# A change to a kernel

A Trainium2 kernel in raw Bass. Each change is traced through the code before it is run; then its result is given, and at the end why.

## The inputs

From the reference program:

~~~python
D_MODEL = 1024
BATCH = 1
SEQ = 256
DEPTH = 1
N_HEADS = 16
HEAD_DIM = 64
ATTN_WIDTH = N_HEADS * HEAD_DIM
KV_LATENT = 128
IDX_HEADS = 8
IDX_DIM = 64
TOPK_MAX = 256
Q_BLOCK = 128
RNN_WIDTH = 1024
RNN_BLOCKS = 16
RNN_BLOCK_DIM = RNN_WIDTH // RNN_BLOCKS
CONV_WIDTH = 4
LRU_C = 8.0
NORM_EPS = 1e-6
SPLITS = (ATTN_WIDTH, KV_LATENT, IDX_HEADS * IDX_DIM, IDX_DIM, IDX_HEADS, ATTN_WIDTH, RNN_WIDTH, RNN_WIDTH, 2 * D_MODEL)
IN_WIDTH = sum(SPLITS)
ROPE_THETA = 500000.0
MLA_HEADS = 8
MLA_NOPE = 64
MLA_ROPE = 32
MLA_V = 64
KV_LORA = 4 * MLA_V
Q_LORA = 3 * KV_LORA
ATTN_Q_BLOCK = 128
MOBA_HEADS = 8
MOBA_HD = 64
MOBA_ROT = MOBA_HD // 4
MOBA_BLOCK = 256
MOBA_TOPK = 3
MOBA_Q_CHUNK = 32
N_GROUPS = 4
EXPERTS_PER_GROUP = 8
N_EXPERTS = N_GROUPS * EXPERTS_PER_GROUP
EXPERT_TOPK = 2
EXPERT_FF = 256
EXPERT_BLOCK = 256
IN_WIDTH_2 = sum(IN_SPLITS)
_drawn_inputs = setup_inputs
def setup_inputs(seed=0):
    out = dict(first_inputs(seed))
    for name, value in second_inputs(seed + 1).items():
        if name != "x":
            out[name + "_2"] = value
    return out
def setup_inputs(seed=0):
    import zlib
    import numpy as np
    out = dict(_drawn_inputs(seed))
    spreads = {}
    factors = {'b_merge': 8.0,
     'kv_norm_gain': 8.0,
     'idx_ln_bias': 3.736,
     'conv_b': 2.815,
     'b_rg_a': 30.679,
     'b_rg_x': 8.0,
     'attn_norm_2': 7.525,
     'q_norm_2': 8.0,
     'kv_norm_2': 6.637,
     'b_router_group_2': 64.0,
     'final_norm_2': 21.599,
     'ffn_norm_2': 8.0,
     'b_router_expert_2': 21.76}
    for name, (base, spread) in spreads.items():
        noise = np.random.default_rng([zlib.crc32(name.encode()), seed]).standard_normal(out[name].shape)
        drawn = base * np.exp(spread * noise) if base else spread * noise
        out[name] = jnp.asarray(drawn.astype(out[name].dtype))
    for name, factor in factors.items():
        out[name] = (out[name] * factor).astype(out[name].dtype)
    return out
~~~

## The kernel

This version passes the check below. Parts that the changes do not touch are left out, as marked.

~~~python
import numpy as np
import concourse.bass as bass
from concourse import mybir
from contextlib import ExitStack
F32 = mybir.dt.float32
F32R = mybir.dt.float32r
I32 = mybir.dt.int32
U32 = mybir.dt.uint32
ACT = mybir.ActivationFunctionType
ALU = mybir.AluOpType
AX = mybir.AxisListType
P = 128
# ... lines 13 to 25 left out
ROPE, MROT = 32, 16
# ... lines 27 to 85 left out
def build(nc, x_t, vecs, consts, w_rg, w_uk, w_uv, w_kr, w_router, w_dense, w_expert, final_row, out):
    ctx = ExitStack()
    with ctx:
        def sb(name, shape, dt=F32):
            return ctx.enter_context(nc.sbuf_tensor(name, shape, dt))
        def sem(name):
            return ctx.enter_context(nc.semaphore(name))
# ... lines 93 to 188 left out
        def xe_block(g, half, couple):
            n = xe_at[g][half, couple]
# ... lines 191 to 211 left out
        D0, D1, L0, L1, TB, QB, OB, UB = [ctx.enter_context(nc.psum_tensor(n, [P, 512], F32))
                                          for n in ("D0", "D1", "L0", "L1", "TB", "QB", "OB", "UB")]
        DB, LB = [D0, D1], [L0, L1]
        ACC = [[D0, D1], [TB, UB]]
        IB = [L0, L1, TB, OB]
        CB = [QB, UB, L0, L1]
        ss2, rinv1, rinv2, inv_raw = TB[:, 0:T], TB[:, T:2 * T], OB[:, 0:T], TB[:, 0:T]
# ... lines 219 to 256 left out
        picked, gathered, xe_ready, weighted, swt_mm, swt_ready = [sem(n) for n in (
            "slots_picked", "tokens_gathered", "tokens_staged", "slot_weights_ready", "slot_weights_transposed",
            "slot_weights_t_ready")]
        gu_done, gate_t, silu_e, act_ready, at_mm, at_ready, y_mm, ye_ready, comb = [sem(n) for n in (
# ... lines 261 to 277 left out
        def kept(eng, stage, i):
            freed(eng, FILL0[stage] + i)
        def filled(eng, stage, i):
            f = FILL0[stage] + i
# ... lines 282 to 288 left out
        def o_bank(m):
            return (UB, OB)[m % 2]
        rounding = {"engine": None, "advance": None}
        def x1_src(eng, stage):
            def src(c, w):
                kept(eng, stage, c // 2)
# ... lines 295 to 405 left out
        def _(pe):
# ... lines 407 to 417 left out
            def open_bank(stage, i):
                f = FILL0[stage] + i
# ... lines 420 to 422 left out
            def chunk(stage, c, src, kc=DC, split=None, per=2, between=None):
                bank = open_bank(stage, c // 2) if c % 2 == 0 else DB[(FILL0[stage] + c // 2) % 2]
                w = unit(UNIT0[stage] + c)
# ... lines 426 to 450 left out
            def chunk_pair(stage, src, split):
                bank = open_bank(stage, 0)
                for u, i in ((0, 0), (0, 1), (0, 2), (1, 0), (1, 1), (0, 3), (1, 2), (1, 3)):
                    w = unit(UNIT0[stage] + u)
# ... lines 455 to 514 left out
            for tt in range(NT):
                mm(QB[:, tt * IDXH:(tt + 1) * IDXH], zc[IDXD:P, 1, tt * P:(tt + 1) * P], ident[IDXD:P, IDXD:IDXD + IDXH],
                   start=(tt == 0), stop=(tt == NT - 1), skip_group_check=True)
            mm(OB[:, 0:T], C("center", P)[0:IDXD], zc[0:IDXD, 1, :], start=True, stop=True).then_inc(centered, 1)
# ... lines 519 to 527 left out
            def idx_scores(j0):
                for j in (j0, j0 + 2):
                    if j >= 4:
                        pe.wait_ge(idx_acc, j - 2)
                    for tt, (c0, n) in enumerate(((0, P), (P, T))):
                        for i in range(2):
                            lo = IDXD * i
                            last = mm(IB[(j + i) % 4][:, c0:c0 + n], qi[lo:lo + IDXD, j // 2, tt * P:(tt + 1) * P],
# ... lines 536 to 552 left out
            def values(n):
# ... lines 554 to 556 left out
                mm((OB, TB)[n % 2][:, :], cT[:, (n // 2) * P:(n // 2 + 1) * P],
# ... lines 558 to 567 left out
            def score_pair(a, q_of, k_of):
                pe.wait_ge(probs, a) if a else pe.wait_ge(gates, 8)
                for tt in range(NT):
                    c0, n = (0, P) if tt == 0 else (P, T)
                    for j in range(2):
                        last = mm(LB[j][:, c0:c0 + n], q_of(j, tt), k_of(j, n), start=True, stop=True)
# ... lines 574 to 609 left out
            def keys(m):
                if m:
                    pe.wait_ge(kk_ready, m)
                mm(QB[:, 0:T], wuk[:, m, :], cT, start=True, stop=True).then_inc(kk_mm, 1)
# ... lines 614 to 651 left out
            sum_folded(N_ATT2, QB, hT)
# ... lines 653 to 689 left out
            for k in range(DC):
                last = mm3(QB[0:2 * ROPE, 0:T], (wkr_hi, wkr), h2, np.s_[:, k, :], np.s_[:, k, :], k == 0, k == DC - 1)
# ... lines 692 to 718 left out
            def half_chunk(stage, i, src):
                bank, w = open_bank(stage, i), unit(UNIT0[stage] + i)
# ... lines 721 to 727 left out
                if todo:
                    chunk(*todo.pop(0), h2)
                else:
                    half_chunk("omoba", moba_todo.pop(0), (ob_hi, oB))
            for m in range(H2 + 1):
                a = H1 + 2 * m
                if m == H2:
                    pe.wait_ge(lo_of["ob"], 4)
                    gate_fill()
                if 0 < m < H2 // 2:
                    moba_scores(m)
                elif H2 // 2 <= m < H2:
                    h = 2 * m - H2
                    if h == 0:
                        kept(pe, "uq", 3)
                        kept(pe, "ukvk", 1)
                        kept(pe, "ukvv", 1)
                        pe.wait_ge(kr_ready, 3)
                    score_pair(a, lambda j, tt: qh[0:HD2 + ROPE, h + j, tt * P:(tt + 1) * P],
                               lambda j, n: kh[0:HD2 + ROPE, h + j, 0:n])
                if m:
                    transposes(a - 2)
                gate_fill()
                if m:
                    transposes(a - 1)
                if m < H2:
                    gate_fill()
                if m:
                    h, v = (2 * m - 2) % H2, (vb if 2 * m - 2 < H2 else vh)
                    pe.wait_ge(rooted, N_CKV2 + 1)
                    pv_pair(a - 2, lambda j, s: v[:, s, (h + j) * HD2:(h + j + 1) * HD2])
            while moba_todo:
                gate_fill()
            pe.wait_ge(lo_of["oa"], 4)
            for i in range(4):
                half_chunk("omla", i, (oa_hi, oA))
            pe.wait_ge(padz, 1)
            pe.wait_ge(s_in["wkr_wrt"], 32)
            def route(i):
                kept(pe, "out2", i)
                if i == 0:
                    pe.wait_ge(lo_of["oa"], 4)
                for c in (2 * i, 2 * i + 1):
                    for tt in range(NT):
                        mm(OB[:, tt * 64:tt * 64 + NG + NE], xT[:, c, tt * P:(tt + 1) * P], wrt[:, c, :],
                           start=(c + tt == 0), stop=(c == DC - 1), skip_group_check=True)
            def sum_tokens(*chunks):
                for c in chunks:
                    for tt in range(NT):
                        last = mm(OB[:, P + tt:P + tt + 1], x1_sq[:, c, tt * P:(tt + 1) * P], ones[:, 0:1],
                                  start=False, stop=(c == DC - 1), skip_group_check=True)
                return last
            chunk_pair("out2", (m2_hi, tg2), "m2")
            for c in range(2, 8):
                chunk("out2", c, (m2_hi, tg2))
                if c in (3, 5, 7):
                    route(c // 2 - 1)
            pe.wait_ge(folded, 3)
            sum_tokens(0)
            route(3)
            pe.wait_ge(sq, SQ0[N_FFN] + 4)
            sum_tokens(6, 7).then_inc(ssq, 1)
            pe.wait_ge(pt_ready, H1 + 2 * H2)
            for h in range(2):
                for tt in range(NT):
                    for c in range(4):
                        last = mm(ACC[tt][h][:, c * P:(c + 1) * P], xT[:, 4 * h + c, tt * P:(tt + 1) * P], ident,
                                  start=(c == 0), stop=False, skip_group_check=True)
                    last.then_inc(x2_in, 1)
            pe.wait_ge(onehot, 1)
            A = rt[:, 320:384]
            mm(QB[:, 0:2 * NE], C("before", P), A, start=True, stop=False, skip_group_check=True)
            mm(QB[:, NE:2 * NE], ones, A[:, 0:NE], start=False, stop=True, skip_group_check=True).then_inc(cnt_mm, 1)
            mm(L1[:, 0:2 * NE], ones, A, start=True, stop=True).then_inc(cnt_mm, 1)
            X, G, M, DN = L0, L1, OB, QB
# ... lines 803 to 810 stand in the diff
                        last = mm(into[:, c * P:(c + 1) * P], htok[:, tt, (c0 + c) * P:(c0 + c + 1) * P],
                                  sel[:, g % 2, tt, :], start=(tt == 0), stop=(tt == NT - 1))
                return last
            def sw_transposes(p):
                pe.wait_ge(weighted, p + 1)
                if p:
                    pe.wait_ge(at_ready, p)
                for tt in range(NT):
                    last = nc.tensor.transpose(M[:, tt * P:(tt + 1) * P], sw[:, p % 2, tt, :], ident)
                    if tt == 0:
                        last.then_inc(panel_used, 2)
                last.then_inc(swt_mm, 1)
# ... lines 823 to 830 stand in the diff
                    for m in range(2):
                        for e in range(2):
                            at_ = (2 * m + e) * WIN
                            last = mm(G[at_:at_ + WIN, 0:FF], x(4 * h + k, e), w[e][:, k, m, :],
                                      start=(h + k == 0), stop=(h * 4 + k == DC - 1))
                    if counted and (k == 1 or k == 3 and h == 0):
                        last.then_inc(panel_used, 2)
                return last
            def idle_products(n):
# ... lines 840 to 849 stand in the diff
                    return xe_block(p // 2, c // 4, p % 2)[:, c % 4, e * WIN:(e + 1) * WIN]
                if p + 2 >= PAIRS:
# ... lines 852 to 859 stand in the diff
                if p == 0:
                    sw_transposes(0)
            def act_transposes(p):
                b = p % 2
                for k in range(2):
                    last = nc.tensor.transpose(M[:, k * P:(k + 1) * P], th[:, b, FF + k * P:FF + (k + 1) * P], ident)
                return last
            def down(p, b, counted=True):
                w = [expert_panel(pe, 6 * p + 4 + h).rearrange("p (k e f) -> p k e f", e=2, k=2) for h in range(2)]
                if p + 1 == PAIRS:
                    pe.wait_ge(second_half[PANELS - 1], 16)
                for k in range(2):
                    for h in range(2):
                        for e in range(2):
                            at_ = (2 * h + e) * WIN
                            last = mm(DN[at_:at_ + WIN, :], actT[:, b, k, e * WIN:(e + 1) * WIN], w[h][:, k, e, :],
                                      start=(k == 0), stop=(k == 1))
                    if k == 0 and counted:
                        last.then_inc(panel_used, 2)
                return last
            def last_down(h):
                w = expert_panel(pe, PANELS - 2 + h).rearrange("p (k e f) -> p k e f", e=2, k=2)
                for k in range(2):
                    if h and k:
                        pe.wait_ge(second_half[PANELS - 1], 16)
                    for q in range(2):
                        for e in range(2):
                            at_ = (2 * q + e) * WIN
                            last = mm((DN, X)[h][at_:at_ + WIN, 0:256], actT[:, (PAIRS - 1) % 2, k, e * WIN:(e + 1) * WIN],
                                      w[:, k, e, q * 256:(q + 1) * 256], start=(k == 0), stop=(k == 1))
                last.then_inc(y_mm, 1)
            def last_combine(h):
                pe.wait_ge(ye_ready, PAIRS + h)
                for turn in range(2):
                    if turn:
                        pe.wait_ge(half_added, 2 * h + 2)
                    for tt in range(NT):
                        q = (tt + turn) % 2
                        rows = slice(2 * WIN * q, 2 * WIN * (q + 1))
                        mm(ACC[tt][h][:, q * 256:(q + 1) * 256], swT[(PAIRS - 1) % 2][rows, tt * P:(tt + 1) * P],
                           ye[rows, (PAIRS - 1) % 2, h * 256:(h + 1) * 256],
                           start=False, stop=True, skip_group_check=True).then_inc(x2_ready if turn else half_added, 1)
            def add_experts(b, tt, release=0):
                for h in range(2):
                    rows = slice(2 * WIN * h, 2 * WIN * (h + 1))
                    last = mm(ACC[tt][h][:, :], swT[b][rows, tt * P:(tt + 1) * P], ye[rows, b, :],
                              start=False, stop=False, skip_group_check=True)
                    if release and h == 0:
                        last.then_inc(panel_used, release)
                return last
            def combine(p):
                pe.wait_ge(ye_ready, p + 1)
                pe.wait_ge(swt_ready, p + 1)
# ... lines 913 to 919 stand in the diff
            with pe.If(uncrowded):
                for p in range(PAIRS):
                    gate_up(p)
                    if 0 < p < PAIRS - 1:
                        combine(p - 1)
                    if p // 2 + 1 < GROUPS:
                        gather(p // 2 + 1, p % 2)
                    if p + 1 == PAIRS:
                        idle_products(2)
                    pe.wait_ge(act_ready, p + 1)
                    pe.wait_ge(swt_ready, p + 1)
                    act_transposes(p).then_inc(at_mm, 1)
                    pe.wait_ge(at_ready, p + 1)
                    if p:
                        pe.wait_ge(ye_ready, p)
                    if p + 1 < PAIRS:
                        down(p, p % 2).then_inc(y_mm, 1)
                        sw_transposes(p + 1)
                last_down(0)
                last_down(1)
                last_combine(0)
                last_combine(1)
            with pe.Else():
                for p in range(PAIRS):
                    with pe.Fori(0, WINDOWS) as j:
                        w = j + (p * WINDOWS + 1)
                        pe.wait_ge(picked, w + 1)
                        for c in range(DC):
                            for tt in range(NT):
                                last = mm(X[:, c * 2 * WIN:(c + 1) * 2 * WIN], htok[:, tt, c * P:(c + 1) * P],
                                          sel[:, 0, tt, 0:2 * WIN], start=(tt == 0), stop=(tt == NT - 1))
                        last.then_inc(gathered, 1)
                        pe.wait_ge(weighted, w + 1)
# ... lines 953 to 959 stand in the diff
                        pe.wait_ge(swt_ready, w)
                        act_transposes(0).then_inc(at_mm, 1)
                        pe.wait_ge(at_ready, w)
                        down(p, 0, counted=False).then_inc(y_mm, 1)
                        pe.wait_ge(ye_ready, w)
                        add_experts(0, 0)
                        add_experts(0, 1).then_inc(comb, 1)
                    pe.wait_ge(comb, (p + 1) * WINDOWS)
                    nc.tensor.transpose(M[:, 0:P], ident, ident).then_inc(panel_used, 12)
                for n in range(2 * NT):
                    nc.tensor.transpose(M[:, 0:P], ident, ident).then_inc(x2_ready, 1)
        @block.scalar
        def _(act):
            A_ = nc.scalar.activation
            taken = [0]
            def advance(n):
                while taken[0] < min(n, DENSE_UNITS):
                    j = taken[0]
                    if j == 0:
                        act.wait_ge(s_in["first_unit"], 16)
                    elif j % 2 == 0 or j == 1:
                        act.wait_ge(arrived[(j // 2) % DRING], 16 * (j // 2 // DRING + 1))
                    if j >= HI_UNITS:
                        act.wait_ge(unit_done, j - HI_UNITS + 1)
                    if j == 0:
                        A_(r32(hi_unit(0)[:, 0:UNIT // 2]), dense_unit(0)[:, 0:UNIT // 2], ACT.Copy).then_inc(first_half_ready, 1)
                    w = np.s_[:, 0 if j else UNIT // 2:width(j)]
                    A_(r32(hi_unit(j)[w]), dense_unit(j)[w], ACT.Copy).then_inc(hi_ready, 1)
                    taken[0] += 1
            rounding["engine"], rounding["advance"] = act, advance
            def round_pieces(name, full, hi, wait, pieces=4, per=2):
                for i in range(pieces):
                    wait(i)
                    A_(r32(hi[:, per * i:per * i + per, :]), full[:, per * i:per * i + per, :],
                       ACT.Copy).then_inc(hi_of[name], 1)
            def squares(n, src, dst=scr):
                nch = NORMS[n][0]
                if n and dst is scr:
                    act.wait_ge(ssq, n)
                for c in range(0, nch, 2):
                    w = min(2, nch - c)
                    A_(dst[:, c:c + w, :], src(c, w), ACT.Square).then_inc(sq, 1)
            def rootmean(n):
                act.wait_ge(ssq, n + 1)
                if n:
                    act.wait_ge(rinvd, n)
                act.wait_ge(vstep, 1)
                A_(root[:], UB[:, 0:T], ACT.Sqrt, bias=sp[:, 9, 0:1], scale=1.0 / NORMS[n][1]).then_inc(rooted, 1)
            def x_in(c, w):
                act.wait_ge(s_in["x0" if c < 4 else "x1"], 16)
                return xT[:, c:c + w, :]
            act.dma_start(xT[:, 0:4, :], x_half(0)).then_inc(s_in["x0"], 16)
            act.wait_ge(vstep, 1)
            A_(stat[:, 1, 2, 1:2], sp[:, 9, 0:1], ACT.Copy)
            act.wait_ge(s_in["vec"], 16)
            for c in range(DC):
                if c == 4:
                    advance(1)
                if c % 4 == 0:
                    act.wait_ge(s_in["x0" if c < 4 else "x1"], 16)
                A_(r32(x0_hi[:, c, :]), xT[:, c, :], ACT.Copy, scale=V("norm_gain", c)).then_inc(hi_of["x0"], 1)
            advance(2)
            squares(N_X, x_in)
            act.wait_ge(vstep, 1)
            A_(stat[:, 0, 2, 0:1], sp[:, 9, 0:1], ACT.Sqrt)
            advance(HI_UNITS)
            rootmean(N_X)
            advance(HI_UNITS + 2)
            act.wait_ge(centered, 1)
            A_(widx, QB[:, 0:2 * IDXH].rearrange("p (a b) -> p a b", a=2), ACT.Copy,
               scale=float(IDXH ** -0.5)).then_inc(widx_ready, 1)
            A_(sq1[:, 1, :], OB[:, 0:T], ACT.Square).then_inc(sq, 1)
            for i in range(4):
                if i == 2:
                    advance(HI_UNITS + 3)
# ... lines 1035 to 1074 left out
            def v1_in(n):
                act.wait_ge(v1_mm, n + 1)
                A_(v1[n // 2][:, (n % 2) * 512:(n % 2 + 1) * 512], (OB, TB)[n % 2][:, :], ACT.Copy).then_inc(v1_ready, 1)
# ... lines 1078 to 1099 left out
            def decays(c0, c1):
                for c in range(c0, c1):
# ... lines 1102 to 1107 left out
            def exps(a):
                act.wait_ge(maxed, a + 1)
                for tt in range(NT):
                    c0, n = (0, P) if tt == 0 else (P, T)
                    last = A_(LB[a % 2][:, c0:c0 + n], LB[a % 2][:, c0:c0 + n], ACT.Exp,
# ... lines 1113 to 1119 left out
            def half_tanh(f, stage, i):
                bank = filled(act, stage, i)
# ... lines 1122 to 1132 left out
            def keys_in(m):
# ... lines 1134 to 1136 left out
                A_(kk[:, m % 2, :], QB[:, 0:T], ACT.Copy).then_inc(kk_ready, 1)
# ... lines 1138 to 1185 left out
            def keep(stage, i, dst, n=2):
                bank = filled(act, stage, i)
# ... lines 1188 to 1259 left out
            A_(rt[:, 850:852], OB[:, P:P + 2], ACT.Sqrt, bias=sp[:, 9, 0:1], scale=1.0 / D).then_inc(rooted, 1)
# ... lines 1261 to 1272 left out
            X, G, M, DN = L0, L1, OB, QB
            def sw_in(p):
# ... lines 1275 to 1277 left out
                A_(swT[p % 2], M[:, 0:T], ACT.Copy).then_inc(swt_ready, 1)
            def gate_tanh(b):
                return A_(th[0:2 * WIN, b, 0:FF], G[0:2 * WIN, 0:FF], ACT.Tanh, scale=0.5)
            def act_in(b):
                return A_(actT[:, b], M[:, 0:2 * P].rearrange("p (a b) -> p a b", a=2)[:, :, 0:2 * WIN], ACT.Copy)
            def down_in(b):
                return A_(ye[:, b, :], DN[:, :], ACT.Copy)
# ... lines 1285 to 1299 left out
            with act.If(uncrowded):
                for p in range(PAIRS):
                    act.wait_ge(gu_done, p + 1)
# ... lines 1303 to 1320 left out
                for h in range(2):
                    act.wait_ge(y_mm, PAIRS + h)
                    A_(ye[:, (PAIRS - 1) % 2, h * 256:(h + 1) * 256], (DN, X)[h][:, 0:256], ACT.Copy).then_inc(ye_ready, 1)
# ... lines 1324 to 1326 left out
            with act.Else():
                for p in range(PAIRS):
                    with act.Fori(0, WINDOWS) as j:
                        w = j + (p * WINDOWS + 1)
                        act.wait_ge(swt_mm, w)
                        A_(swT[0], M[:, 0:T], ACT.Copy).then_inc(swt_ready, 1)
                        act.wait_ge(gu_done, w)
# ... lines 1334 to 1342 left out
        def _(pool):
            g = nc.gpsimd
            for n in range(DENSE_UNITS):
                pool.wait_ge(hi_ready, n + 1)
                for half in range(2):
                    cols = np.s_[:, half * width(n) // 2:(half + 1) * width(n) // 2]
# ... lines 1349 to 1352 left out
        def _(dve):
# ... lines 1354 to 1401 left out
            def scaled(stage, i, dst, scale):
                bank = filled(dve, stage, i)
# ... lines 1404 to 1412 left out
            norm(N_KIDX, lambda c: OB[:, 0:T], lambda c: kiT, "idx_ln_gain")
# ... lines 1414 to 1419 left out
            for j in range(IDXH):
# ... lines 1421 to 1423 left out
                for tt, (c0, n) in enumerate(tiles):
                    acc = score[:, c0:c0 + n]
                    last = stt(acc, IB[j % 4][:, c0:c0 + n], widx[:, tt, j:j + 1],
                               acc if j else C("causal", n, c0), ALU.mult, ALU.add)
                last.then_inc(idx_acc, 1)
            dve.wait_ge(idx_acc, IDXH)
            for tt, (c0, n) in enumerate(tiles):
                s = score[:, c0:c0 + n]
# ... lines 1432 to 1459 left out
            def bias_max(a):
# ... lines 1461 to 1470 left out
                for tt, (c0, n) in enumerate(tiles):
                    last = v.reduce_max(stat[:, a % 2, 0, tt:tt + 1], sa[:, c0:c0 + n], axis=AX.X, negate=True)
                last.then_inc(maxed, 1)
            def normalise(a):
# ... lines 1475 to 1478 left out
                for tt, (c0, n) in enumerate(tiles):
                    last = v.tensor_scalar(E[:, a % 2, c0:c0 + n], LB[a % 2][:, c0:c0 + n],
                                           stat[:, a % 2, 2, tt:tt + 1], None, ALU.mult)
                last.then_inc(probs, 1)
            def silu2(f, stage, i, dst):
                bank = DB[(FILL0[stage] + i) % 2]
# ... lines 1485 to 1535 left out
            def proj_end(stage, i, gate, other=None):
                bank = filled(dve, stage, i)
# ... lines 1538 to 1540 left out
                if other is not None:
                    kept(dve, stage, i)
                    v.tensor_tensor(g, g, other[:, 2 * i:2 * i + 2, :], ALU.add).then_inc(mixed, 1)
            def out_end(stage, i):
                bank = filled(dve, stage, i)
# ... lines 1546 to 1573 left out
            for half, squared in enumerate((scr, hT)):
                for i in (2, 3):
                    fold(squared, i, SQ0[N_FIN1] + 2 * i + 1 + half)
# ... lines 1577 to 1582 left out
            step(v.tensor_tensor(ss2, QB[:, 0:T], rinv[:], ALU.mult))
# ... lines 1584 to 1630 left out
            step(v.tensor_tensor(rot[64:96, 0, 0:T], QB[0:32, 0:T], cst[0:32, CST["cos_mla"]:CST["cos_mla"] + T], ALU.mult))
            step(v.tensor_tensor(rot[64:96, 1, 0:T], QB[32:64, 0:T], cst[32:64, CST["sin_mla"]:CST["sin_mla"] + T], ALU.mult))
# ... lines 1633 to 1657 left out
                    normalise(a + 1)
                if m >= 2:
                    head_split(m - 2)
            tg_a, tg_b = tg2[:, 0:8, :], tg2[:, 8:16, :]
            kept(dve, "gates", 7)
            proj_end("omoba", 0, tg_b)
            head_split(7)
            proj_end("omoba", 1, tg_b)
            for i in range(2, 4):
                proj_end("omoba", i, tg_b)
            for i in range(4):
                proj_end("omla", i, tg_a, tg_b)
                rest_of("m2", tg_a, m2_hi, 1, 2, i)
            for i in range(4):
                out_end("out2", i)
                if i in (1, 2):
                    dve.wait_ge(sq, SQ0[N_FFN] + i + 1)
                    ins = v.tensor_tensor(x1_sq[:, 0:2, :], x1_sq[:, 0:2, :], x1_sq[:, 2 * i:2 * i + 2, :], ALU.add)
                    step(ins)
                    if i == 2:
                        v.tensor_tensor(x1_sq[:, 0, :], x1_sq[:, 0, :], x1_sq[:, 1, :], ALU.add).then_inc(folded, 1)
            lgs = rt[:, 768:848].rearrange("p (a b) -> p a b", a=2)
            step(v.memset(lgs[:, :, NE + NG:40], TAKEN))
            def pair(a, n):
                return rt[:, a:a + 2 * n].rearrange("p (a b) -> p a b", a=2)
            iota = C("iota", SLOTS)
            gtop, gidx, gsel = pair(16, 8), pair(32, 8), pair(48, 8)
            oh, pen, em = pair(64, NG), pair(72, NG), pair(80, NE)
            etop, eidx, esel = pair(144, 8), pair(160, 8), pair(176, 8)
            OH = rt[:, 192:320].rearrange("p (a e b) -> p a e b", a=2, e=2)
            negm, sums, ex, diff = rt[:, 384:386], rt[:, 386:388], rt[:, 388:390], rt[:, 390:392]
            wgt, tmp = pair(400, 2), rt[:, 408:410]
            cnt, rank, wv, part = rt[:, 416:448], pair(560, NE), pair(624, NE), pair(688, NE)
            gpad = lgs[:, :, NE:NE + 8]
            dve.wait_ge(rooted, N_FFN + 1)
            v.reciprocal(rt[:, 848:850], rt[:, 850:852]).then_inc(rinvd, 1)
            dve.wait_ge(rinvd, N_FFN + 1)
            for tt in range(NT):
                last = stt(lgs[:, tt, 0:NE + NG], OB[:, tt * 64:tt * 64 + NE + NG], rt[:, 848 + tt:849 + tt],
                           V("b_router", 0, NE + NG), ALU.mult, ALU.add)
            step(last)
            for tt in range(NT):
                last = v.max(out=gtop[:, tt, :], in_=gpad[:, tt, :])
            step(last)
            for tt in range(NT):
                last = v.max_index(gidx[:, tt, :].bitcast(U32), gtop[:, tt, :], gpad[:, tt, :])
            step(last)
            step(v.tensor_tensor(oh, iota[:, 0:NG].unsqueeze(1).to_broadcast([P, 2, NG]),
                                 gidx[:, :, 0:1].bitcast(U32).to_broadcast([P, 2, NG]), ALU.is_equal))
            e4 = em.rearrange("p t (a b) -> p t a b", a=NG)
            step(v.tensor_scalar(pen, oh, -0.5, -TAKEN, ALU.add, ALU.mult))
            step(v.tensor_tensor(e4, lgs[:, :, 0:NE].rearrange("p t (a b) -> p t a b", a=NG),
                                 pen.unsqueeze(3).to_broadcast([P, 2, NG, EPG]), ALU.min))
            for tt in range(NT):
                last = v.max(out=etop[:, tt, :], in_=em[:, tt, :])
            step(last)
            for tt in range(NT):
                last = v.max_index(eidx[:, tt, :].bitcast(U32), etop[:, tt, :], em[:, tt, :])
            step(last)
            step(v.tensor_tensor(OH, iota[:, 0:NE].unsqueeze(1).unsqueeze(1).to_broadcast([P, 2, 2, NE]),
                                 eidx[:, :, 0:2].bitcast(U32).unsqueeze(3).to_broadcast([P, 2, 2, NE]), ALU.is_equal))
            v.tensor_tensor(pair(320, NE), OH[:, :, 0, :], OH[:, :, 1, :], ALU.add).then_inc(onehot, 1)
            v.tensor_scalar(negm, gtop[:, :, 0], -1.0, None, ALU.mult).then_inc(gate_neg, 1)
            v.tensor_tensor(diff, etop[:, :, 1], etop[:, :, 0], ALU.subtract).then_inc(topd, 1)
            dve.wait_ge(onehot, 1)
            v.tensor_scalar(rank, pair(320, NE), -1.0, BIG, ALU.add, ALU.mult).then_inc(vstep, 1)
            count[0] += 1
            X, G = L0, L1
            def pick(into, experts, shift=None):
                n = experts.stop - experts.start
                return v.tensor_tensor(into.rearrange("p t (e s) -> p t e s", e=n),
                                       rank[:, :, experts].unsqueeze(3).to_broadcast([P, NT, n, WIN]),
                                       iota[:, 0:WIN].unsqueeze(1).unsqueeze(1).to_broadcast([P, NT, n, WIN])
                                       if shift is None else
                                       iota[:, bass.ds(shift, WIN)].unsqueeze(1).unsqueeze(1).to_broadcast([P, NT, n, WIN]),
# ... lines 1733 to 1739 stand in the diff
                    last = v.tensor_tensor(
                        sw[:, b, tt, :].rearrange("p (h e s) -> p h e s", h=2, e=2),
                        chosen[:, tt, :].rearrange("p (e s) -> p e s", e=2).unsqueeze(1).to_broadcast([P, 2, 2, WIN]),
                        wv[:, tt, 2 * p:2 * p + 2].unsqueeze(1).unsqueeze(3).to_broadcast([P, 2, 2, WIN]), ALU.mult)
                return last
            def weights(p):
                if p >= 2:
                    dve.wait_ge(swt_mm, p - 1)
                dve.wait_ge(picked, p // 2 + 1)
                weigh(p % 2, sel[:, (p // 2) % 2, :, 2 * WIN * (p % 2):2 * WIN * (p % 2 + 1)], p).then_inc(weighted, 1)
            dve.wait_ge(cnt_mm, 1)
            dve.wait_ge(vstep, count[0])
            step(v.tensor_tensor(rank, rank, QB[:, 0:2 * NE].rearrange("p (a b) -> p a b", a=2), ALU.add))
            picks(0)
            dve.wait_ge(cnt_mm, 2)
            step(v.reduce_sum(cnt, L1[:, 0:2 * NE].rearrange("p (a b) -> p b a", a=2), axis=AX.X))
            step(v.reduce_max(tmp[:, 0:1], cnt, axis=AX.X))
            step(v.tensor_scalar(tmp[:, 0:1], tmp[:, 0:1], float(WIN), None, ALU.is_le))
            v.tensor_copy(rt[:, 544:545].bitcast(I32), tmp[:, 0:1]).then_inc(flagged, 1)
            def staged(into, tokens, c0, n):
# ... lines 1760 to 1768 stand in the diff
                for couple in range(2):
# ... lines 1770 to 1776 stand in the diff
            step(v.tensor_scalar(tmp, ex, 1.0, None, ALU.add))
            step(v.tensor_tensor(tmp, tmp, sums, ALU.mult))
            step(v.reciprocal(wgt[:, :, 0], tmp))
            step(v.tensor_tensor(wgt[:, :, 1], wgt[:, :, 0], ex, ALU.mult))
            v.tensor_tensor(wv, OH[:, :, 0, :], wgt[:, :, 0:1].to_broadcast([P, NT, NE]), ALU.mult)
            step(v.tensor_tensor(part, OH[:, :, 1, :], wgt[:, :, 1:2].to_broadcast([P, NT, NE]), ALU.mult))
            step(v.tensor_tensor(wv, wv, part, ALU.add))
            def expert_act(b, done, tanhs, n):
                t_ = th[0:2 * WIN, b, 0:FF]
                dve.wait_ge(tanhs, n)
                stt(t_, t_, 1.0, G[0:2 * WIN, 0:FF], ALU.add, ALU.mult).then_inc(done, 1)
                dve.wait_ge(done, n)
                return stt(th[0:2 * WIN, b, FF:2 * FF], t_, 0.5, G[2 * WIN:4 * WIN, 0:FF])
            def layer_out():
                dve.wait_ge(s_in["last_gain"], 16)
                for tt in range(NT):
                    dve.wait_ge(x2_sq, tt + 1)
                    last = v.tensor_tensor(y_out[:, tt, 0:512], ACC[tt][0][:, :], last_gain[:, 0:512], ALU.mult)
                dve.wait_ge(x2_sq, 2 * NT)
                v.tensor_tensor(stat[:, :, 1, 0], stat[:, :, 0, 0], stat[:, :, 0, 1], ALU.add).then_inc(x2_ms, 1)
                dve.wait_ge(x2_root, 1)
                v.reciprocal(stat[:, :, 1, 1], stat[:, :, 2, 0]).then_inc(x2_inv, 1)
                dve.wait_ge(x2_inv, 1)
                for tt in range(NT):
                    stt(y_out[:, tt, 512:1024], ACC[tt][1][:, :], stat[:, tt, 1, 1:2],
# ... lines 1802 to 1809 stand in the diff
                picks(1)
                for p in range(PAIRS):
                    if p >= 2:
                        dve.wait_ge(at_mm, p - 1)
                    expert_act(p % 2, silu_e, gate_t, p + 1).then_inc(act_ready, 1)
                    if p + 2 < PAIRS:
                        weights(p + 2)
                    if p % 2 and (p + 3) // 2 < GROUPS:
                        picks((p + 3) // 2)
                    if p // 2 + 1 < GROUPS:
# ... lines 1820 to 1826 stand in the diff
                    with dve.Fori(0, WINDOWS) as j:
                        w = j + (p * WINDOWS + 1)
# ... lines 1829 to 1835 stand in the diff
                layer_out()
def chunks_of(w):
    k, m = w.shape
    return w.reshape(k // P, P, m // P, P).transpose(2, 1, 0, 3).reshape(m // P, P, k)
def k_major(w):
    k, m = w.shape
    return w.reshape(k // P, P, m).transpose(1, 0, 2)
def by_chunk(v):
    return v.reshape(-1, P).T
def units_of(a):
    return a.reshape(P, -1, UNIT).transpose(1, 0, 2)
def constants():
    f = np.float32
    t = np.arange(T, dtype=f)
    i = np.arange(P)
    c = {}
    c["ident"] = np.eye(P)
    c["center"] = np.where(i[:, None] < 64, (i[:, None] == i[None, :] % 64) - 1.0 / 64.0, 0.0)
    r = i % 64
    partner = np.where(r < 8, i + 8, np.where(r < 16, i - 8, -1))
    c["swap"] = (i[:, None] == partner[None, :])
    c["before"] = i[:, None] < i[None, :]
    tok = np.concatenate([np.tile(i[:, None], (1, P)), np.tile(i[:, None] + P, (1, T))], 1)
    key = np.concatenate([np.arange(P), np.arange(T)])[None, :]
    c["causal"] = np.where(key <= tok, 0.0, -BIG)
    c["dist"] = np.where(key <= tok, -(tok - key), -BIG)
    def tables(rot):
        half = rot // 2
        inv = np.power(f(500000.0), -np.arange(half, dtype=f) / f(half)).astype(f)
        ang = (t[:, None] * inv[None, :]).astype(f)
        return np.cos(ang).T, np.sin(ang).T
    cos, sin = tables(ROPE)
    rows = i % 16
    c["cos_mla"] = cos[rows]
    c["sin_mla"] = sin[rows] * np.where(i % 32 < 16, -1.0, 1.0)[:, None]
    cos, sin = tables(MROT)
    c["cos_moba"] = np.where((r < 16)[:, None], cos[r % 8], 1.0)
    c["sin_moba"] = sin[r % 8] * np.where(r < 8, -1.0, np.where(r < 16, 1.0, 0.0))[:, None]
    c["iota"] = np.tile(np.arange(SLOTS), (P, 1))
    return np.ascontiguousarray(np.concatenate([c[n] for n in CST], 1).astype(f))
def pack(g):
    w = g["w_in"][0]
    cut = np.cumsum([0, 1024, 128, 512, 64, 8, 1024, 1024, 1024, 2048])
    q, ckv, qi, ki, wi, ga, xr, gr, mg = [w[:, a:b] for a, b in zip(cut[:-1], cut[1:])]
    w2 = g["w_in_2"][0]
    cut = np.cumsum([0, QL, KL, ROPE, 512, 512, 512, D, D])
    cq, ck, kr, qb, kb, vb, gA, gB = [w2[:, a:b] for a, b in zip(cut[:-1], cut[1:])]
    half = ROPE // 2
    uq = g["w_uq_2"][0].reshape(QL, H2, HD2 + ROPE)
    uq = np.concatenate([uq, uq[:, :, HD2 + half:], uq[:, :, HD2:HD2 + half]], 2)
    uqu = np.pad(chunks_of(uq.reshape(QL, H2 * P)), ((0, 0), (0, 0), (0, UNIT - QL)))
    ukv = g["w_ukv_2"][0].reshape(KL, H2, 2 * HD2)
    uk = chunks_of(ukv[:, :, :HD2].reshape(KL, 512)).transpose(1, 0, 2).reshape(P, UNIT)
    uv = k_major(ukv[:, :, HD2:].reshape(KL, 512)).reshape(P, UNIT)
    parts = [chunks_of(a) for a in (np.concatenate([ckv, ki, np.pad(wi, ((0, 0), (0, 64 - IDXH)))], 1), qi, xr, q, ga, gr, mg,
                                    g["w_rnn_proj"][0], g["w_attn_proj"][0], g["w_out"][0], cq, ck, qb, kb)]
    parts.append(units_of(k_major(vb).reshape(P, 4 * UNIT)))
    parts += [uqu, uv[None], uk[None], chunks_of(np.concatenate([gA, gB], 1))]
    for name in ("w_o_moba_2", "w_o_mla_2"):
        parts.append(units_of(chunks_of(g[name][0]).transpose(1, 0, 2).reshape(P, 4 * UNIT)))
    parts.append(chunks_of(g["w_out_2"][0]))
    dense = np.concatenate(parts, 0)
    dense = dense.reshape(-1, 2, P, UNIT).transpose(0, 2, 1, 3).reshape(-1, P, 2 * UNIT)
    gate, up, down = (g[n][0] for n in ("w_exp_gate_2", "w_exp_up_2", "w_exp_down_2"))
    gu = np.stack([gate, up], 1).reshape(NE, 2, 2, 4, P, FF).transpose(0, 2, 4, 3, 1, 5).reshape(NE, 2, P, 2 * UNIT)
    dn = down.reshape(PAIRS, 2, 2, P, 2, 512).transpose(0, 4, 3, 2, 1, 5).reshape(PAIRS, 2, P, 2 * UNIT)
    order = []
    for e in range(0, NE, 2):
        order += [gu[e, 0], gu[e + 1, 0], gu[e, 1], gu[e + 1, 1], dn[e // 2, 0], dn[e // 2, 1]]
    expert = np.stack(order)
    idx2 = lambda a: np.concatenate([a, a])
    cols = {"conv_w": g["conv_w"][0].reshape(CONV * 8, P).T, "idx_ln_gain": idx2(g["idx_ln_gain"][0])[:, None],
            "idx_ln_bias": idx2(g["idx_ln_bias"][0])[:, None], "final_norm_gain": by_chunk(g["final_norm_gain"]),
            "ones": np.ones((P, P), np.float32),
            "b_router": np.tile(np.concatenate([g["b_router_expert_2"][0].reshape(-1), g["b_router_group_2"][0]]), (P, 1))}
# ... lines 1911 to 1918 left out
    wkr = k_major(np.concatenate([kr, kr[:, half:], kr[:, :half]], 1)).reshape(P, -1)
# ... lines 1920 to 1939 left out
~~~

## The check

Each version is built for the chip and then run in the instruction-level simulator with its race detector on. The run must end, and the outputs must be finite and agree with the reference within bounds. A version can fail by a data race, a semaphore race, a deadlock, NaN or inf, wrong values, a read of memory that it has not written, or a refusal by the build. The simulator fills memory that was never written with NaN and refuses most reads of bytes that still belong to an earlier tile.

## Change 1, to the kernel above

~~~diff
--- before.py
+++ after.py
@@ -803,8 +803,12 @@
             def gather(g, half):
                 pe.wait_ge(picked, g + 1)
                 if g:
-                    pe.wait_ge(xe_ready, 2 * g + half + 1)
+                    pe.wait_ge(xe_ready, 2 * g + half + 2)
                 gather_chunks(X, g, 4 * half, 4).then_inc(gathered, 1)
+            def gather_first():
+                pe.wait_ge(picked, 1)
+                gather_chunks(X, 0, 0, 2).then_inc(gathered, 1)
+                gather_chunks(DN, 0, 2, 2).then_inc(gathered, 1)
             def gather_chunks(into, g, c0, n):
                 for c in range(n):
                     for tt in range(NT):
@@ -823,8 +827,8 @@
             def gate_up_half(p, h, x, counted=True):
                 w = [expert_panel(pe, 6 * p + 2 * h + e).rearrange("p (k m f) -> p k m f", m=2, k=4) for e in range(2)]
                 for k in range(4):
-                    if k == 2 and h and p == 0 and counted:
-                        pe.wait_ge(xe_ready, 3)
+                    if k == 2 and p == 0 and counted:
+                        pe.wait_ge(xe_ready, 4 if h else 2)
                     if k == 2 and h and p + 1 == PAIRS:
                         for e in range(2):
                             pe.wait_ge(second_half[6 * p + 2 + e], 16)
@@ -840,10 +844,7 @@
                 for _ in range(n):
                     mm(X[:, :], ident, htok[:, 0, 0:512], start=True, stop=True)
             def gate_up(p):
-                if p == 0:
-                    pe.wait_ge(picked, 1)
-                    gather_chunks(DN, 0, 4, 2).then_inc(gathered, 1)
-                pe.wait_ge(xe_ready, 2 * (p // 2) + (3 if p else 1))
+                pe.wait_ge(xe_ready, 2 * (p // 2) + (4 if p else 1))
                 if p:
                     pe.wait_ge(act_ready, p)
                 def x(c, e):
@@ -852,8 +853,10 @@
                     idle_products(4)
                 gate_up_half(p, 0, x)
                 if p == 0:
-                    gather_chunks(M, 0, 6, 2).then_inc(gathered, 1)
-                    pe.wait_ge(xe_ready, 2)
+                    pe.wait_ge(picked, 1)
+                    gather_chunks(M, 0, 4, 2).then_inc(gathered, 1)
+                    gather_chunks(X, 0, 6, 2).then_inc(gathered, 1)
+                    pe.wait_ge(xe_ready, 3)
                 if p + 1 == PAIRS:
                     combine(p - 1)
                 gate_up_half(p, 1, x).then_inc(gu_done, 1)
@@ -913,7 +916,7 @@
                 add_experts(p % 2, 0, release=2 if p + 2 < PAIRS else 0)
                 add_experts(p % 2, 1).then_inc(comb, 1)
             pe.wait_ge(htok_ready, 2)
-            gather(0, 0)
+            gather_first()
             pe.wait_ge(htok_ready, 4)
             pe.wait_ge(flagged, 1)
             uncrowded = pe.value_load(rt[0:1, 544:545].bitcast(I32), min_val=0, max_val=1)
@@ -953,7 +956,7 @@
                         for tt in range(NT):
                             last = nc.tensor.transpose(M[:, tt * P:(tt + 1) * P], sw[:, 0, tt, :], ident)
                         last.then_inc(swt_mm, 1)
-                        pe.wait_ge(xe_ready, w + 1)
+                        pe.wait_ge(xe_ready, w + 2)
                         gate_up_half(p, 0, lambda c, e: xe[:, c, e * WIN:(e + 1) * WIN], counted=False)
                         gate_up_half(p, 1, lambda c, e: xe[:, c, e * WIN:(e + 1) * WIN], counted=False).then_inc(gu_done, 1)
                         pe.wait_ge(act_ready, w)
@@ -1733,7 +1736,7 @@
                                        ALU.is_equal)
             def picks(g):
                 if g >= 2:
-                    dve.wait_ge(gathered, 2 * g - 1)
+                    dve.wait_ge(gathered, 2 * g)
                 pick(sel[:, g % 2], slice(4 * g, 4 * g + 4)).then_inc(picked, 1)
             def weigh(b, chosen, p):
                 for tt in range(NT):
@@ -1760,9 +1763,8 @@
                 return v.tensor_tensor(into, tokens, V("ffn_norm_2", c0, n).unsqueeze(2).to_broadcast([P, n, 2 * WIN]),
                                        ALU.mult)
             def stage(g, half):
-                dve.wait_ge(gathered, 2 * g + half + (2 if g else 1))
-                if g:
-                    dve.wait_ge(gu_done, 2 * g - 2 + half)
+                dve.wait_ge(gathered, 2 * g + half + 3)
+                dve.wait_ge(gu_done, 2 * g - 2 + half)
                 stage_chunks(X, g, half, 0, 4).then_inc(xe_ready, 1)
             def stage_chunks(bank, g, half, c0, n):
                 tokens = bank[:, 0:n * P].rearrange("p (a b) -> p a b", a=n)
@@ -1770,7 +1772,9 @@
                     last = staged(xe_block(g, half, couple)[:, c0:c0 + n, :],
                                   tokens[:, :, 2 * WIN * couple:2 * WIN * (couple + 1)], 4 * half + c0, n)
                 return last
-            stage(0, 0)
+            for c0, bank in ((0, X), (2, QB)):
+                dve.wait_ge(gathered, 1 + c0 // 2)
+                stage_chunks(bank, 0, 0, c0, 2).then_inc(xe_ready, 1)
             dve.wait_ge(flagged, 1)
             dve.wait_ge(expg, 2)
             dve.wait_ge(expt, 1)
@@ -1802,8 +1806,8 @@
                         last_gain[:, 512:1024]).then_inc(out_scaled, 1)
             uncrowded = dve.value_load(rt[0:1, 544:545].bitcast(I32), min_val=0, max_val=1)
             with dve.If(uncrowded):
-                for c0, bank in ((0, QB), (2, OB)):
-                    dve.wait_ge(gathered, 2 + c0 // 2)
+                for c0, bank in ((0, OB), (2, X)):
+                    dve.wait_ge(gathered, 3 + c0 // 2)
                     stage_chunks(bank, 0, 1, c0, 2).then_inc(xe_ready, 1)
                 weights(0)
                 weights(1)
@@ -1820,7 +1824,7 @@
                         stage(p // 2 + 1, p % 2)
                 layer_out()
             with dve.Else():
-                dve.wait_ge(xe_ready, 1)
+                dve.wait_ge(xe_ready, 2)
                 weights(0)
                 dve.wait_ge(weighted, 1)
                 for p in range(PAIRS):
@@ -1829,7 +1833,7 @@
                         pick(sel[:, 0, :, 0:2 * WIN], slice(2 * p, 2 * p + 2), j * WIN).then_inc(picked, 1)
                         dve.wait_ge(picked, w + 1)
                         weigh(0, sel[:, 0, :, 0:2 * WIN], p).then_inc(weighted, 1)
-                        dve.wait_ge(gathered, w + 1)
+                        dve.wait_ge(gathered, w + 2)
                         staged(xe, X[:, :].rearrange("p (a b) -> p a b", a=DC), 0, DC).then_inc(xe_ready, 1)
                         expert_act(0, silu_e, gate_t, w).then_inc(act_ready, 1)
                         dve.wait_ge(comb, w)
~~~

### Trace

1. Hunks in order.
 - PE `gather`: wait `xe_ready` becomes 2g+half+2. New `gather_first`: token chunks 0,1 into X (L0) and 2,3 into DN (QB), one `gathered` increment each.
 - `gate_up_half`: for p == 0 and `counted`, waits at k == 2 in both halves (2, then 4).
 - `gate_up` head: the DN gather is removed; wait is 1 for p = 0, else 2*(p//2)+4.
 - `gate_up` middle: chunks 4,5 into M (OB), 6,7 into X, wait `xe_ready` 3.
 - `gather(0, 0)` becomes `gather_first()`.
 - PE Else: `xe_ready` w+2.
 - DVE `picks`: `gathered` 2g. `stage`: `gathered` 2g+half+3, `gu_done` unconditional.
 - DVE before the branch: X then QB staged, `xe_ready` 1 and 2. In If: OB then X staged, after `gathered` 3 and 4.
 - DVE Else: `xe_ready` 2 before the loop, `gathered` w+2 inside it.

2. Group 0 on the uncrowded path. PE issues: X with chunks 0,1 (`gathered` 1), QB with 2,3 (2), M with 4,5 (3), X with 6,7 (4). DVE takes `dve.wait_ge(gathered, 1 + c0 // 2)`: 1 for X, 2 for QB; then `3 + c0 // 2`: 3 for OB, 4 for X. The banks match in order, and DN is QB, M is OB on the PE side. `stage_chunks(bank, 0, half, c0, 2)` reads columns 0:256, exactly what `gather_chunks(..., 2)` writes at `c * P` for c = 0,1, on all 128 partitions. No column is read unwritten. The gain index is 4*half+c0: 0, 2, 4, 6, matching the token chunks.

3. Consumption. `gate_up(0)` waits `xe_ready` 1 and reads x(0), x(1). At k == 2, h == 0 it waits 2, which covers x(2), x(3). Before half 1 it waits 3, covering x(4), x(5); at k == 2 it waits 4, covering x(6), x(7). Each of the eight chunks has its wait; both couples are in each `stage_chunks`, whose last instruction increments, so pair 1 is covered too.

4. QB is now written earlier, before `flagged`. Could the count in it still be needed? `mm(QB[:, 0:2 * NE], ...)` is read by `step(v.tensor_tensor(rank, rank, QB[...], ALU.add))`, and `picks(0)`, reading `rank`, follows it on DVE. `gather_first` begins with `pe.wait_ge(picked, 1)`. The pick consumes the result of that read, and `step` is used throughout as the completed step before a dependent one, so the read is finished. The second count sits in L1, not QB. Closed by the `picked` wait.

5. X is rewritten with chunks 6,7 inside `gate_up(0)`. Its earlier reader, the staging of chunks 0,1, posts `xe_ready` 1, which PE awaited at the head of `gate_up(0)`. X is next written by `gather(1, 0)`, waiting 2+0+2 = 4, posted by the staging of 6,7. `gather(1, 1)` waits 5, posted by `stage(1, 0)`. No overlap of PE write and DVE read.

6. OB and QB after staging. `sw_transposes(0)` writes M after half 1, so after `xe_ready` 4, and OB staging posted 3. `down(0)` writes DN after `xe_ready` 2 was awaited. At the moment M is gathered, the router sums of OB have been consumed: `lgs` is read from OB before `onehot`, and the ScalarE root over `OB[:, P:P + 2]` posts the `rooted` value DVE awaited before that. PE awaited `onehot`. Closed.

7. Does the gather into X disturb open accumulation? The gate/up group stays open in G = L1, across halves. The Trainium skill's PSUM page says `first_mm` clears the whole 2 KiB bank in the written quadrants, and only that bank. M and X are other banks. Inside X each chunk's two-step group closes before the next starts, so clearing bits does not lose a sum.

8. htok. `gather_first` runs after `htok_ready` 2 and reads columns for chunks 0 to 3, as `(c0 + c) * P` gives; that is the same set the old `gather(0, 0)` read under that same wait. Chunks 4 to 7 come after `htok_ready` 4.

9. Later groups. Total for group 0 is 4 on both semaphores. g = 1: `stage(1, 0)` waits `gathered` 5 and posts 5; `stage(1, 1)` waits 6 and posts 6. `gate_up(1)` waits 4; `gate_up(2)` and `gate_up(3)` wait 6. For a middle group g = 4, the gathers are the 11th and 12th: 2*4+0+3 = 11, then 12; p = 8 waits 8+4 = 12. With 32 experts, 16 pairs, 8 groups: g = 7 posts 17 and 18; p = 14 and 15 wait 14+4 = 18, so X is also free for `idle_products`. `gu_done` values 2g-2+half are unchanged for g >= 1, and no g = 0 call to `stage` remains.

10. `picks(g)` reuses `sel[:, g % 2]` when group g-2 is gathered: 4+2(g-2) = 2g. For g = 2 this is 4, for g = 7 it is 14. It matches. DVE reaches `picks(2)` at p = 1 before `stage(1, 1)`, needing only `gathered` 4: no cycle.

11. Could the start deadlock? PE `gather_first` needs `picked` 1 and `htok_ready` 2, nothing from staging, and issues both gathers at once. DVE then posts 1 and 2, and `flagged` was issued earlier. In If, DVE needs `gathered` 3, whose PE predecessor is half 0, needing `xe_ready` 2, already posted. Half 1 needs 3 and 4, posted before `weights(0)`. DVE's `stage(1, 0)` at p = 0 needs `gather(1, 0)`, which needs `picked` 2 from `picks(1)`, before the loop. `expert_act` at p = 0 needs gate_up(0), already free to run. No cycle.

12. Crowded path. Before the branch both counters now reach 2. First window w = 1: DVE waits `gathered` 3, PE waits `xe_ready` 3; each window adds one, so w+2 holds to the last. PE's write of X waits `picked` w+1 = 2, posted only after DVE's `dve.wait_ge(xe_ready, 2)`, so the earlier X staging is over. QB is written by `down` after `xe_ready` 3. The new wait in `gate_up_half` is shut out by `counted`, so the loop carries no constant wait on `xe_ready`.

13. Names and legality. In DVE, `X, G = L0, L1` precedes the loop, QB and OB come from `build`, and `stage_chunks` is defined just above. VectorE reads one PSUM operand with an SBUF gain, allowed by the Trainium skill's PSUM page. `gathered` is raised by PE alone and `xe_ready` by DVE alone in every printed line, so no mixed increments arise there. ScalarE lines 1285 to 1320 and the panel-loading code are left out and might wait on these counters; no printed line shows that.

14. Weighing. Every shifted constant agrees with four increments per group 0 (two in the crowded path). The riskiest new access is the early PE write of QB, closed by `pe.wait_ge(picked, 1)` behind the DVE read of the counts; next is the second use of X, closed by `xe_ready` 1 and then 4. No fault was found; the forecast is a pass.

Verdict before the run: it passes the check (chance of passing: 90 in 100).

### Result

The version passed the check. It also gave the right result on a Trainium2 chip.

## Why change 1 passed

A near version failed with a data race:

~~~text
PsumBankConflict: PSUM bank conflict (core 0): DVE READ(L0) and the earlier PE WRITE(L0) both use PSUM bank 2, partitions 0-31, and nothing orders them: the earlier instruction is PE instruction #3612 and engine DVE is only synchronized with PE instructions through #3608.
Prior Instruction I-4600 :  PE Matmult out=[dt.float32@L0_set+384:[[512, 128], [1, 128]]] in=[dt.float32@wkr_set+128:[[512, 128], [1, 128]], dt.float32@big_set+9600:[[18944, 128], [1, 128]]] start_tensor_calc=False stop_tensor_calc=True tile_size=(128, 128) tile_position=(0, 0)  update:S[tokens_gathered]++1
[cut]
~~~

From that version to this one:

~~~diff
--- before.py
+++ after.py
@@ -808,6 +808,6 @@
             def gather_first():
                 pe.wait_ge(picked, 1)
-                gather_chunks(X[:, 0:2 * P], 0, 0, 2).then_inc(gathered, 1)
-                gather_chunks(X[:, 2 * P:4 * P], 0, 2, 2).then_inc(gathered, 1)
+                gather_chunks(X, 0, 0, 2).then_inc(gathered, 1)
+                gather_chunks(DN, 0, 2, 2).then_inc(gathered, 1)
             def gather_chunks(into, g, c0, n):
                 for c in range(n):
@@ -855,6 +855,6 @@
                 if p == 0:
                     pe.wait_ge(picked, 1)
-                    gather_chunks(DN, 0, 4, 2).then_inc(gathered, 1)
-                    gather_chunks(M, 0, 6, 2).then_inc(gathered, 1)
+                    gather_chunks(M, 0, 4, 2).then_inc(gathered, 1)
+                    gather_chunks(X, 0, 6, 2).then_inc(gathered, 1)
                     pe.wait_ge(xe_ready, 3)
                 if p + 1 == PAIRS:
@@ -1773,7 +1773,7 @@
                                   tokens[:, :, 2 * WIN * couple:2 * WIN * (couple + 1)], 4 * half + c0, n)
                 return last
-            for c0 in (0, 2):
+            for c0, bank in ((0, X), (2, QB)):
                 dve.wait_ge(gathered, 1 + c0 // 2)
-                stage_chunks(X[:, c0 * P:(c0 + 2) * P], 0, 0, c0, 2).then_inc(xe_ready, 1)
+                stage_chunks(bank, 0, 0, c0, 2).then_inc(xe_ready, 1)
             dve.wait_ge(flagged, 1)
             dve.wait_ge(expg, 2)
@@ -1807,5 +1807,5 @@
             uncrowded = dve.value_load(rt[0:1, 544:545].bitcast(I32), min_val=0, max_val=1)
             with dve.If(uncrowded):
-                for c0, bank in ((0, QB), (2, OB)):
+                for c0, bank in ((0, OB), (2, X)):
                     dve.wait_ge(gathered, 3 + c0 // 2)
                     stage_chunks(bank, 0, 1, c0, 2).then_inc(xe_ready, 1)
~~~

The easiest place to break is the split of the first gather: DVE stages chunks 0,1 while PE still writes chunks 2,3. The rule, from the Trainium skill's PSUM page and the message alike, is that two engines may not touch one PSUM bank in the same quadrant unless ordered, even at different columns.

The near version put both parts in `X`. The message's PE write at `L0_set+384`, 128 wide, is the last chunk of `X[:, 2 * P:4 * P]`, and it carries the second `tokens_gathered` increment. DVE had only awaited `gathered` 1, hence "only synchronized with PE instructions through #3608". With two matmuls per chunk, #3612 lies four after #3608, which fits the end of the first part. The DVE read is likely the staging of chunks 0,1.

Here `gather_chunks(DN, 0, 2, 2)` writes QB, and DVE reads it as `(2, QB)` after `gathered` 2. QB's earlier use is over: DVE adds its counts into `rank` before `picks(0)`, and PE awaits `picked` 1. On the uncrowded path L0 is written again only after `pe.wait_ge(xe_ready, 1)`, and M takes chunks 4,5 between.

The trace in hindsight. The forecast was right. Steps 2, 4 and 5 decided it: chunks 0,1 and 2,3 lie in L0 and QB, QB is free after `picked` 1, and L0 is rewritten only after `xe_ready` 1. Recounted: group 0 makes 4 increments, g = 4 reaches 11 and 12, g = 7 reaches 17 and 18, and the crowded windows start at 3. Step 4 rests on the left-out body of `step`, step 8 on the left-out writer of `htok`. The trace never named the overlap of the second gather with the first staging, though its bank list closes it. The pass settles the doubts on the path the inputs took; whether the crowded path ran is not shown, so step 12 counts as not run.

To carry over. When a PSUM result is split so that VectorE reads the first part while TensorE writes the next, check that the parts lie in different banks, and that each bank's earlier reader is awaited before its new write.
